# A change to a kernel

A Trainium2 kernel in raw Bass. Each change is traced through the code before it is run; then its result is given, and at the end why.

## The inputs

From the reference program:

~~~python
D_MODEL = 1024
BATCH = 1
SEQ = 1024
DEPTH = 1
GRID_W = 64
CTX_LEN = 256
D_MIX = D_MODEL
D_MLSTM = D_MIX // 2
D_CONV = D_MIX - D_MLSTM
M_HEADS = 4
V_DIM = D_MLSTM // M_HEADS
QK_DIM = V_DIM // 2
D_QK = M_HEADS * QK_DIM
N_GATES = 4 * M_HEADS
CHUNK = 128
CONV_WIDTH = 31
N_EXPERTS = 64
TOP_K = 8
D_EXPERT = D_MODEL // 4
D_SHARED = D_EXPERT
ROUTE_SCALE = 2.5
EXPERT_BLOCK = 128
EPS = 1e-6
IN_SPLITS = (D_QK, 2 * D_QK, 2 * D_QK + D_MLSTM, 2 * D_QK + 2 * D_MLSTM,
             2 * D_QK + 2 * D_MLSTM + N_GATES, 2 * D_QK + 2 * D_MLSTM + N_GATES + D_CONV)
D_IN = 2 * D_QK + 2 * D_MLSTM + N_GATES + 2 * D_CONV
CHUNK_2 = 64
LEFT_CHUNKS = 8
BAND = LEFT_CHUNKS + 1
ATTN_HEADS = 8
HEAD_DIM = 64
D_ATTN = ATTN_HEADS * HEAD_DIM
MAX_REL = 256
REL_FUTURE = CHUNK_2 - 1
N_REL = REL_FUTURE + MAX_REL + 1
D_SSM = D_MODEL // 2
SSM_GROUP = 16
SSM_GROUPS = D_SSM // SSM_GROUP
SSM_STATE = 64
STEP_MIN = 0.001
STEP_MAX = 0.1
N_BRANCH = 2
N_GROUPS = 4
TOP_K_2 = 2
def setup_inputs(seed=0):
    out = dict(first_inputs(seed))
    for name, value in second_inputs(seed + 1).items():
        if name != "x":
            out[name + "_2"] = value
    return out
def setup_inputs(seed=0):
    import zlib
    import numpy as np
    out = dict(_drawn_inputs(seed))
    spreads = {}
    factors = {'conv_ln_b': 2.819,
     'mix_norm_gain_2': 3.657,
     'b_gate_2': 8.0,
     'q_gain_2': 8.0,
     'k_gain_2': 5.985,
     'rel_bias_2': 5.44,
     'ssm_lambda_re_2': 64.0,
     'ssm_log_step_2': 18.887,
     'ssm_b_re_2': 31.728,
     'ssm_b_im_2': 24.624,
     'ssm_c_re_2': 28.848,
     'ssm_c_im_2': 24.952,
     'b_glu_2': 23.275,
     'group_bias_2': 46.705,
     'expert_bias_2': 33.413,
     'ssm_lambda_im_2': 6.289,
     'ffn_norm_gain_2': 4.721}
    for name, (base, spread) in spreads.items():
        noise = np.random.default_rng([zlib.crc32(name.encode()), seed]).standard_normal(out[name].shape)
        drawn = base * np.exp(spread * noise) if base else spread * noise
        out[name] = jnp.asarray(drawn.astype(out[name].dtype))
    for name, factor in factors.items():
        out[name] = (out[name] * factor).astype(out[name].dtype)
    return out
~~~

## The kernel

This version passes the check below. Parts that the changes do not touch are left out, as marked.

~~~python
import math
from contextlib import ExitStack
import concourse.bass as bass
from concourse import mybir
F32 = mybir.dt.float32
F32R = mybir.dt.float32r
I32 = mybir.dt.int32
ACT = mybir.ActivationFunctionType
ALU = mybir.AluOpType
AX_X = mybir.AxisListType.X
P = 128
D = 1024
KD = D // P
T = 1024
NT = T // P
CTX = 256
NC = CTX // P
EPS = 1e-6
NEG = -1.0e30
H1, DK, DV = 4, 64, 128
D_QK, D_V = H1 * DK, H1 * DV
C_QK, C_V, C_O, C_GT = 0, 2 * D_QK, 2 * D_QK + D_V, 2 * D_QK + 2 * D_V
N_GT = 4 * H1
C_GA = C_GT + N_GT
D_CONV = 512
C_GB = C_GA + D_CONV
KC = D_CONV // P
TAPS = 31
GRID = 64
ROWS = T // GRID
PAD = TAPS // 2
STEPS = NC + NT
# ... lines 33 to 35 left out
class Chain:
    def __init__(self, nc, name):
        self.sem, self.n = nc.alloc_semaphore(name), 0
    def then(self, ins):
        self.n += 1
        return ins.then_inc(self.sem, 1)
    def wait(self, eng):
        eng.wait_ge(self.sem, self.n)
# ... lines 44 to 48 left out
def setup(nc, A, out):
    s = State()
    s.nc, s.A, s.out = nc, A, out
    sb = lambda name, shape, dt=F32: nc.alloc_sbuf_tensor(name, shape, dt)
    s.psum = nc.alloc_psum_tensor("psum", [P, 8 * 512], F32)
    s.bank = [s.psum[:, i * 512:(i + 1) * 512] for i in range(8)]
    s.ident = sb("ident", [P, P])
    s.ones = sb("ones", [P, P])
# ... lines 57 to 65 left out
    with nc.sbuf_tensor("x_cut", [P, NT, D], F32) as s.x_cut:
        pass
    s.x = sb("x", [P, NT, D])
    with nc.sbuf_tensor("hT_cut", [P, KD, T], F32) as s.hT_cut:
        pass
    s.hT = sb("hT", [P, KD, T])
    s.x_sums = sb("x_sums", [P, NT])
    s.act_c = Chain(nc, "act_own")
# ... lines 74 to 80 left out
def sem(s, name):
    s.sems.append(s.nc.alloc_semaphore(name))
    return s.sems[-1]
# ... lines 84 to 89 left out
def stage_condition(s):
    nc, A = s.nc, s.A
    with nc.sbuf_tensor("v1", [P, P], F32) as v1, nc.sbuf_tensor("v2", [18, P], F32) as v2, \
            nc.sbuf_tensor("v3", [TAPS * KC, P], F32) as v3, \
            nc.sbuf_tensor("wada", [P, 2, KD, D], F32) as wada, \
            nc.sbuf_tensor("ada_rows", [66, D], F32) as rows:
# ... lines 96 to 199 left out
class LaterSections:
    TILES, KH = 8, KD // 2
    def __init__(self, s, at, slots, products, part, gain_row):
        self.s, self.at, self.slots, self.products, self.part, self.gain_row = s, at, slots, products, part, gain_row
        self.product_ready, self.added = sem(s, "ada_product_ready"), sem(s, "ada_added")
# ... lines 205 to 208 left out
        A, s = self.s.A, self.s
# ... lines 210 to 279 left out
def stage_norm(s, name, src, n_tiles, dst, gain, shift, loaded=None, rows_to=None, sums=None, keep=None, also=None):
    nc = s.nc
    G = min(4, n_tiles)
    with nc.sbuf_tensor(f"{name}_sq", [P, 2, D], F32) as sq, \
            nc.sbuf_tensor(f"{name}_xn", [P, n_tiles, D], F32) as xn, \
            nc.sbuf_tensor(f"{name}_ss", [P, n_tiles], F32) as ss, \
            nc.sbuf_tensor(f"{name}_rs", [P, n_tiles], F32) as rs:
        summed, inverted, rooted = sem(s, f"{name}_summed"), sem(s, f"{name}_inverted"), sem(s, f"{name}_rooted")
        normed, turned, moved_a, moved_v = (sem(s, f"{name}_{x}") for x in ("normed", "turned", "moved_a", "moved_v"))
        with nc.Block() as block:
# ... lines 290 to 321 left out
            def _(dve):
# ... lines 323 to 338 left out
                for i in range(0, KD * n_tiles // G, 2):
# ... lines 340 to 342 left out
                    if shift:
                        dve.tensor_scalar(to, of, gain(k), shift(k), ALU.mult, ALU.add).then_inc(moved_v, 1)
                    else:
                        dve.tensor_scalar(to, of, gain(k), None, ALU.mult).then_inc(moved_v, 1)
            @block.tensor
            def _(pe):
                for i in range(KD * n_tiles // G):
# ... lines 350 to 352 left out
                    if i >= 8:
                        pe.wait_ge((moved_v, moved_a)[i % 2], (i - 8) // 2 + 1)
# ... lines 355 to 358 left out
def project_plan():
    gab = lambda m, between=(): [("gb", m, 0), ("ga", m, 0), *between, ("gb", m, 1), ("ga", m, 1)]
    last = [entry for i, part in enumerate((("gb", 3, 0), ("ga", 3, 0), ("gb", 3, 1), ("ga", 3, 1))) for entry in (part, ("gate", i, 0))]
    v = lambda t0, t1: [(kind, t, 0) for t in range(t0, t1) for kind in ("v", "gt")]
    qk = [("qk", m, n) for n in range(3) for m in range(4) if n < 2 or m >= 2]
    plan = gab(0) + [None]
# ... lines 365 to 371 stand in the diff
    nc, A = s.nc, s.A
    plan = project_plan()
    by_act = ("kt", "gb")
    place = []
    count = {True: 0, False: 0}
# ... lines 377 to 393 stand in the diff
                nc.sbuf_tensor("ada_gain", [P, 2, 512], F32) as gain_row:
            at = [i for i, entry in enumerate(plan) if entry[0] == "ada"]
            slots = [s.x[:, t:t + 2, :].rearrange("p t (a n) -> p (t a) n", n=512) for t in (2, 4)]
            later = LaterSections(s, at, slots, s.x[:, 6, :].rearrange("p (a n) -> p a n", n=512), part, gain_row)
            later.tile_done = tile_done
            parts_at = {at[j] - lead: 2 * j + kh for j in range(len(at)) for kh, lead in ((0, 2), (1, 1))}
            @block.sync
# ... lines 401 to 407 stand in the diff
                weights.load(sp, 1, C_V, "v")
                sp.wait_ge(tile_done, gated[3] + 1)
                weights.load_gates(sp, 1)
                sp.wait_ge(tile_done, last_of["v"] + 1)
                weights.load(sp, 1, C_O, "o")
            @block.tensor
            def _(pe):
                for i, (kind, a, n) in enumerate(plan):
# ... lines 416 to 422 stand in the diff
                    if kind == "ada":
# ... lines 424 to 430 stand in the diff
                            last = pe.matmul(bank[:, 0:N_GT if kind == "gt" else 512], h[:, k], w[:, k],
                                             start=(k == 0), stop=(k == KD - 1))
                    elif kind == "kt":
                        if i == first["kt"]:
                            pe.wait_ge(moved_v, place[last_of["qk"]])
                        for m in range(2):
                            last = pe.transpose(bank[:, m * P:(m + 1) * P], s.qkT[:, 2 + m, a * P:(a + 1) * P], s.ident[:, :])
# ... lines 438 to 449 left out
            def _(dve):
                dve.wait_ge(biases_in, 64)
# ... lines 452 to 454 left out
                def taps(count):
                    nonlocal taps_done
                    for _ in range(min(count, TAPS * (n_sig // 2) - taps_done)):
# ... lines 458 to 460 left out
                        if tap == 0:
                            dve.wait_ge(moved_v, place[gated[2 * m + 1]])
# ... lines 463 to 467 left out
                for i, (kind, a, n) in enumerate(plan):
                    taps({"kt": 1, "gt": 1, "ada": 0, "gate": 0}.get(kind, 4))
# ... lines 470 to 473 left out
                    if kind == "ada":
                        later.finish(dve, a, bank)
                        dve.sem_inc(moved_v, 1)
                        continue
                    if kind == "gate":
                        gates.vector(dve, a, bank)
                        c.wait(dve)
                        dve.sem_inc(moved_v, 1)
                        continue
                    if kind == "qk":
                        width = CTX if n == 2 else 512
                        bias = s.vec[:, VEC["b_qk"] + a:VEC["b_qk"] + a + 1]
                        moved = dve.tensor_scalar(s.qkT[:, a, n * 512:n * 512 + width], bank[:, 0:width], bias,
                                                  DK ** -0.5 if a >= 2 else 1.0, ALU.add, ALU.mult)
                    elif kind == "v":
                        moved = dve.tensor_tensor(s.v_aug[:, a, :, 0:DV], bank[:, :].rearrange("p (h v) -> p h v", h=H1),
# ... lines 490 to 503 stand in the diff
                        taps(TAPS)
                        dve.wait_ge(sig_ready, n_sig + 1)
                        bias = s.vec[:, VEC["b_gab"] + a:VEC["b_gab"] + a + 1]
                        to = s.upad[:, n * ROWS // 2:(n + 1) * ROWS // 2, PAD:PAD + GRID]
                        moved = dve.scalar_tensor_tensor(to, bank[:, :].rearrange("p (r w) -> p r w", w=GRID), bias,
# ... lines 509 to 511 left out
                    moved.then_inc(moved_v, 1)
                    if i == last_of["gt"]:
                        dve.wait_ge(moved_v, place[i])
# ... lines 515 to 518 left out
            def _(act):
                n_sig = 0
                for i, (kind, a, n) in enumerate(plan):
                    if i in parts_at:
                        later.multiply(act, parts_at[i])
                    if i == last_of["gt"]:
# ... lines 525 to 533 stand in the diff
                    act.wait_ge(tile_done, i + 1)
                    if kind == "kt":
                        act.activation(s.k_tok[:, a, :], bank[:, 0:2 * P], ACT.Copy).then_inc(moved_a, 1)
                    else:
                        if n_sig >= 2:
                            act.wait_ge(moved_v, place[gated[n_sig - 2]])
                        bias = s.vec[:, VEC["b_gab"] + 4 + a:VEC["b_gab"] + 5 + a]
                        act.activation(sig[:, n_sig % 2, :], bank[:, :], ACT.Sigmoid, bias=bias).then_inc(moved_a, 1)
                        act.wait_ge(moved_a, place[i])
                        act.sem_inc(sig_ready, 1)
                        n_sig += 1
            @block.gpsimd
            def _(pool):
                c = s.pool_c
                c.then(pool.memset(s.v_aug[:, :, :, DV:DV + 1], 1.0))
                pool.memset(s.upad[:, :, :], 0.0).then_inc(pads_set, 1)
# ... lines 550 to 555 left out
class Gates:
# ... lines 557 to 610 left out
    def vector(self, dve, step, bank):
        s, c, V, flat, ET = self.s, self.s.dve_c, self.V, self.flat, self.ET
        of = lambda i: bank[:, i * P:i * P + NCOL].rearrange("p (j d h) -> p j d h", j=STEPS, d=2)
# ... lines 614 to 622 left out
        elif step == 2:
# ... lines 624 to 638 left out
            dve.sem_inc(self.mt_ready, 1)
        else:
            c.link(dve, dve.tensor_copy(s.NMT[:, :], bank[0:NCOL, 0:P]))
class MixerWeights:
    AT = 196576
    def __init__(self, s):
        self.ring = s.nc.alloc_sbuf_tensor_at("w_ring", [P, 2, KD, 512], F32, offset=self.AT)
        self.w_in = s.A["w_in"][0].rearrange("(k p) n -> p k n", p=P)
        self.ready = {k: sem(s, f"w_{k}_in") for k in ("qk", "v", "gt", "o", "gab0", "gab1")}
    def load(self, sp, slot, c0, name, to=0, n=512):
        for k in range(0, KD, 4):
            sp.dma_start(self.ring[:, slot, k:k + 4, to:to + n], self.w_in[:, k:k + 4, c0:c0 + n]).then_inc(self.ready[name], 16)
# ... lines 651 to 660 left out
    s.mixer_weights = MixerWeights(s)
def mixer_inputs(s):
    nc = s.nc
    sb = lambda name, shape: s.mixer.enter_context(nc.sbuf_tensor(name, shape, F32))
    stage_norm(s, "norm_c", s.ctx_tok, NC, s.hcT, lambda k: s.mod[:, 1, k, 1:2], lambda k: s.mod[:, 0, k, 1:2], s.ctx_in, also=s.mixer_weights.load_first)
    stage_norm(s, "norm_x", s.x, NT, s.hT, lambda k: s.mod[:, 1, k, 0:1], lambda k: s.mod[:, 0, k, 0:1], s.x_in)
    s.gates = sb("gates", [P, STEPS, N_GT])
    s.qkT = sb("qkT", [P, 4, T + CTX])
    s.k_tok = sb("k_tok", [P, STEPS, D_QK])
    s.v_aug = sb("v_aug", [P, STEPS, H1, DV + 1])
    s.sig_o = s.x[:, NT // 2:NT, :].rearrange("p t (a n) -> p (t a) n", a=2)
    s.upad, s.y = sb("upad", [P, ROWS, GRID + 2 * PAD]), sb("conv_y", [P, KC, T])
    s.E, s.EM, s.MX, s.EI, s.EN, s.WS, s.EA = (sb(n, [P, STEPS, 2, H1]) for n in ("E", "EM", "MX", "EI", "EN", "WS", "EA"))
# ... lines 674 to 679 stand in the diff
    pairs = [(j, d, k) for j in range(STEPS) for d in range(2) for k in range(H1 // 2)]
    P0 = NC * H1
    PS = (STEPS - 1) * H1
    NV = len(pairs) - P0
    W = DV + 1
    s.h = s.x[:, 0:NT // 2, :].rearrange("p t (a n) -> p (t a) n", a=2)
# ... lines 686 to 692 stand in the diff
    lanes = lambda i: slice(i * DK, (i + 1) * DK)
    with ExitStack() as stack:
        sb = lambda n, shape: stack.enter_context(nc.sbuf_tensor(n, shape, F32))
        neg_mask, decay, pt = sb("neg_mask", [P, 2, P]), sb("decay", [P, 2, H1, P]), sb("pt", [P, 2, 2, P])
        wv, state, inter, hsum = (sb(n, [P, 2, 2, W]) for n in ("wv", "c_state", "inter", "hsum"))
        dn, EA2 = sb("dn", [P, 2, 2, 2]), sb("EA2", [P, STEPS, 2, H1 // 2])
        of_head, of_group, group_of = sb("of_head", [NCOL, H1]), sb("of_group", [NCOL, 2 * STEPS]), sb("group_of", [NCOL, 2 * STEPS])
# ... lines 700 to 702 left out
        masks_set, maxima_set, maxima_done, masked, exp_ready = (sem(s, f"m_{x}") for x in ("masks_set", "maxima_set", "maxima_done", "masked", "exp_ready"))
        scores_done, pt_ready, wv_ready, local_done, state_moved = (sem(s, f"m_{x}") for x in ("scores_done", "pt_ready", "wv_ready", "local_done", "state_moved"))
# ... lines 705 to 710 stand in the diff
        with nc.Block() as block:
            @block.gpsimd
            def _(pool):
                c = s.pool_c
                for p, (j, d, k) in enumerate(pairs[:PS]):
# ... lines 716 to 723 left out
                    for i in range(2):
                        h = 2 * k + i
                        pool.tensor_scalar(wv[:, p % 2, i, :], s.v_aug[:, tile_of(j, d), h, :], s.WS[:, j, d, h:h + 1],
                                           None, ALU.mult).then_inc(wv_ready, 1)
            @block.tensor
            def _(pe):
                def maxima(g):
                    for i in range(2):
# ... lines 732 to 744 stand in the diff
                        last.then_inc(mean_done, 1)
                for p, (j, d, k) in enumerate(pairs):
                    v = p - P0
                    if v in (-4, -3):
                        n = v + 4
                        for m in range(KC):
                            pe.wait_ge(squared, n * KC + m + 1)
                            last = pe.matmul(s.bank[4 + n][:, :], s.ones[:, :], sqy[:, m, n * N:(n + 1) * N], start=(m == 0), stop=(m == KC - 1))
                        last.then_inc(var_done, 1)
                    if v == 0:
                        pe.wait_ge(centred, 2 * KC)
                    if v == 1:
# ... lines 757 to 764 stand in the diff
                            pe.wait_ge(combined, v - 1)
                        pe.wait_ge(state_moved, p - H1 + 1)
                        for i in range(2):
# ... lines 768 to 779 stand in the diff
                    if p < PS:
                        pe.wait_ge(wv_ready, 2 * (p + 1))
                        if p >= 1:
# ... lines 783 to 791 stand in the diff
                    j, d, _ = pairs[P0 + 2 * g]
                    act.wait_ge(masked, g + 1)
                    for h in range(H1):
                        one = decay[:, g % 2, h, :]
# ... lines 796 to 807 stand in the diff
                    if v >= 2:
                        act.wait_ge(combined, v - 1)
                    for i in range(2):
                        h = 2 * k + i
                        act.activation(inter[:, v % 2, i, :], s.bank[out_banks(v) + i][:, 256:256 + W], ACT.Copy,
# ... lines 813 to 815 left out
                    for t, h in ended[2 * r:2 * r + 2]:
                        act.wait_ge(state_moved, H1 * j)
                        s.act_c.wait(act)
                        square(t, h)
# ... lines 820 to 825 stand in the diff
                        s.act_c.wait(act)
                        square(t, h)
                s.act_c.wait(act)
            @block.vector
            def _(dve):
                c = s.dve_c
                heads = lambda i: s.EA[lanes(i), :, :, :].rearrange("p j d (k i) -> p (j d k) i", i=2)[:, :, i]
# ... lines 833 to 844 left out
                c.wait(dve)
                dve.sem_inc(maxima_set, 1)
# ... lines 847 to 851 left out
                def mask(g):
# ... lines 853 to 856 left out
                    dve.tensor_tensor(decay[:, g % 2, :, :], s.bank[6].rearrange("p (h n) -> p h n", h=H1),
                                      neg_mask[:, d:d + 1, :].to_broadcast([P, H1, P]), ALU.add).then_inc(masked, 1)
                def weights(v):
                    k = pairs[P0 + v][2]
                    dve.wait_ge(exp_ready, 2 * (v + 1))
# ... lines 862 to 868 stand in the diff
                    if v % 2 == 1 and 0 <= v + 1 < NV:
                        mask((v + 1) // 2)
                    if 0 <= v + 1 < NV:
                        weights(v + 1)
                    if v >= 0:
                        dve.wait_ge(inter_ready, 2 * (v + 1))
                        H, D2 = hsum[:, v % 2, :, :], dn[:, v % 2, :, :]
                        dve.tensor_tensor(H, both(out_banks(v))[:, :, 0:W], inter[:, v % 2, :, :], ALU.add).then_inc(combined, 1)
# ... lines 877 to 882 left out
                        first = j < (bwd_tile(t) if not d else t + NC)
                        for i in range(2):
                            h = 2 * k + i
                            to = s.h[:, t, h * DV:(h + 1) * DV]
                            if first:
                                c.then(dve.tensor_scalar(to, H[:, i, 0:DV], D2[:, i, 1:2], None, ALU.mult))
                            else:
                                c.then(dve.scalar_tensor_tensor(to, H[:, i, 0:DV], D2[:, i, 1:2], to, ALU.mult, ALU.add))
# ... lines 891 to 897 stand in the diff
                        dve.wait_ge(var_done, n + 1)
                        dve.tensor_scalar(s.rstd_y[:, n * N:(n + 1) * N], s.bank[4 + n][:, :], 1.0 / D_CONV, EPS,
                                          ALU.mult, ALU.add).then_inc(var_read, 1)
                    if INVERT <= v < INVERT + 2 * KC:
# ... lines 902 to 908 left out
                c.wait(dve)
                dve.sem_inc(out_done, 1)
                dve.wait_ge(y_done, 2 * KC)
def stage_mix(s):
# ... lines 913 to 918 stand in the diff
    with nc.Block() as block:
        @block.tensor
        def _(pe):
            for u in range(NU):
                pe.wait_ge(h_ready, 2 * H1 * (u + 1))
                if u >= 2:
                    pe.wait_ge(moved_v, 2 * (u - 1))
# ... lines 926 to 932 left out
        def _(dve):
            c = s.dve_c
            hs = s.hs[:, :]
            def move(u):
                dve.wait_ge(turned, 2 * u + 1)
                for k in range(2):
                    dve.tensor_scalar(to_hT(u, k), half(u, k), gain(k), None, ALU.mult).then_inc(moved_v, 1)
            c.link(dve, dve.tensor_scalar(hs, hs, 1.0 / DV, EPS, ALU.mult, ALU.add))
# ... lines 941 to 946 stand in the diff
                                             s.sig_o[:, t, cols], ALU.mult, ALU.mult).then_inc(h_ready, 1)
# ... lines 948 to 950 left out
        @block.scalar
# ... lines 952 to 957 stand in the diff
                    g, b = VEC["conv_ln_g"] + m, VEC["conv_ln_b"] + m
                    s.act_c.then(act.activation(s.hT[:, KD // 2 + m, n * N:(n + 1) * N], s.y[:, m, n * N:(n + 1) * N], ACT.Silu,
                                                scale=s.vec[:, g:g + 1], bias=s.vec[:, b:b + 1]))
                act.wait_ge(turned, 2 * u + 2)
                for k in range(2, H1):
                    act.activation(to_hT(u, k), half(u, k), ACT.Copy, scale=gain(k)).then_inc(moved_a, 1)
class Post:
    def __init__(self, s, name, y, post, stack, loaded=None, x_back=None):
# ... lines 966 to 968 left out
        self.ss = stack.enter_context(s.nc.sbuf_tensor(f"{name}_pss", [P, NT], F32))
        self.summed, self.inverted, self.rooted, self.scaled, self.x_summed = (
            sem(s, f"{name}_p_{x}") for x in ("summed", "inverted", "rooted", "scaled", "x_summed"))
        self.added = [sem(s, f"{name}_p_added_{x}") for x in ("v", "p")]
    def scalar(self, act, t):
        one = self.ss[:, t:t + 1]
# ... lines 975 to 977 left out
    def sum_x(self, act, t):
        act.wait_ge(self.added[t % 2], t // 2 + 1)
# ... lines 980 to 982 left out
    def add(self, eng, t):
# ... lines 984 to 989 left out
        eng.tensor_tensor(x, x, self.y[:, t % self.slots, :], ALU.add).then_inc(self.added[t % 2], 1)
    def vector(self, dve, t):
        one = self.ss[:, t:t + 1]
# ... lines 993 to 1003 left out
class OutNorm:
    LAG = 2
    def __init__(self, s, name, stack, src_T, src_low, w_src, x_src, gain, shift, rows_to, keep, router, src_high=None, post=None, bias_src=None, y=None):
        self.s, self.src_T, self.src_low, self.w_src, self.x_src = s, src_T, src_low, w_src, x_src
        self.columns = (gain, shift) if shift else (gain,)
        self.shift, self.rows_to, self.keep, self.router, self.bias_src = shift, rows_to, keep, router, bias_src
        nc = s.nc
        sb = lambda n, shape, dt=F32: stack.enter_context(nc.sbuf_tensor(f"{name}_{n}", shape, dt))
        with nc.sbuf_tensor(f"{name}_w_low", [P, KD, D], F32) as self.w_low:
# ... lines 1013 to 1021 left out
        self.ss, self.sums = sb("ss", [P, NT]), sb("sums", [P, NT])
# ... lines 1023 to 1025 left out
        self.b_in, self.x_in, self.w_cut, self.w_ready, self.src_cut = (new(x) for x in ("b_in", "x_in", "w_cut", "w_ready", "src_cut"))
        self.src_ready = [new(f"src_ready_{x}") for x in ("v", "p")]
        self.spread, self.gain_set, self.shift_set = (new(x) for x in ("spread", "gain_set", "shift_set"))
        self.done, self.moved, self.y_summed, self.y_inverted, self.y_rooted, self.y_scaled = (
            new(x) for x in ("done", "moved", "y_summed", "y_inverted", "y_rooted", "y_scaled"))
        self.added = [new(f"added_{x}") for x in ("v", "p")]
# ... lines 1032 to 1199 left out
        one = sums[:, t:t + 1]
# ... lines 1201 to 1312 left out
        sb = lambda n, shape: stack.enter_context(self.s.nc.sbuf_tensor(n, shape, F32))
# ... lines 1314 to 1318 left out
        A = self.s.A
# ... lines 1320 to 1347 left out
        c.then(dve.match_replace(out=self.rest[:, t, :], in_to_replace=self.top[:, t, :], in_values=self.biased[:, t, :], imm_value=NEG))
# ... lines 1349 to 1368 left out
def stage_dispatch(s, mo, gate, mask, start, idx, row_w, side=None):
    nc = s.nc
    E, K, NB, name = mo.E, mo.K, mo.NB, mo.name
    with nc.sbuf_tensor(f"{name}_key", [P, NT, E], F32) as key, nc.sbuf_tensor(f"{name}_blocks", [P, E], F32) as blocks, \
            nc.sbuf_tensor(f"{name}_before", [P, NT + 1, E], F32) as before, nc.sbuf_tensor(f"{name}_ends", [P, E + 1], F32) as ends, \
            nc.sbuf_tensor(f"{name}_base", [P, E], F32) as base, nc.sbuf_tensor(f"{name}_keys", [P, NT, 8], F32) as keys, \
            nc.sbuf_tensor(f"{name}_dest", [P, NT, K], I32) as dest, nc.sbuf_tensor(f"{name}_pair", [P, NT, K, 3], F32) as pair, \
            nc.sbuf_tensor(f"{name}_hit", [P, E], F32) as hit, nc.sbuf_tensor(f"{name}_tok_i", [P, NT], I32) as tok_i, \
            nc.sbuf_tensor(f"{name}_empty_i", [P, P], I32) as empty_i, nc.sbuf_tensor(f"{name}_empty", [P, P, 3], F32) as empty, \
            nc.sbuf_tensor(f"{name}_back", [P, P, 3], F32) as back:
# ... lines 1379 to 1462 left out
def stage_experts(s, mo, start, idx, row_w):
# ... lines 1464 to 1467 left out
    with ExitStack() as stack:
        sb = lambda n, shape, dt=F32: stack.enter_context(nc.sbuf_tensor(f"{name}_{n}", shape, dt))
# ... lines 1470 to 1483 left out
        added = sem(s, f"{name}_added")
# ... lines 1485 to 1699 left out
        self.w_in, self.gu_done, self.silu_ready, self.hid_ready, self.down_done, self.moved = (
            sem(s, f"sh_{x}") for x in ("w_in", "gu_done", "silu_ready", "hid_ready", "down_done", "moved"))
# ... lines 1702 to 1706 left out
        A = self.s.A
# ... lines 1708 to 1759 left out
    nc, A = s.nc, s.A
# ... lines 1761 to 1811 left out
GRP, SG, SP_ = 32, 16, 64
GG = GRP // 2
# ... lines 1814 to 1825 left out
        self.row = stack.enter_context(s.nc.sbuf_tensor("rext", [H2, REXT + 1], F32))
# ... lines 1827 to 1838 left out
        row, lo, hi = self.row, self.LO, self.LO + N_REL
# ... lines 1840 to 1847 left out
class SsmParameters:
# ... lines 1849 to 1851 left out
        sb = lambda name, shape: stack.enter_context(s.nc.sbuf_tensor(name, shape, F32))
# ... lines 1853 to 1871 left out
        self.ins, self.b_in, self.c_in, self.inputs_ready = (sem(s, f"s_{x}") for x in ("ins", "b_in", "c_in", "inputs_ready"))
# ... lines 1873 to 1896 left out
    def tables(self, pool, tmp):
# ... lines 1898 to 1900 left out
        for d in range(L2 + 1):
            pr, pi = wide(self.PW[:, 0, d, :], SG), wide(self.PW[:, 1, d, :], SG)
            cr, ci = self.CT[:, 0], self.CT[:, 1]
            t0, t1 = part(0, GG, SG), part(1, GG, SG)
# ... lines 1905 to 1919 left out
        A = self.s.A
# ... lines 1921 to 2023 left out
def stage_qkv(s, qT, kT, v_tok, q_tok, k_tok, bias, ssm):
    nc, A = s.nc, s.A
    w_src = A["w_in_2"][0].rearrange("(k p) n -> p k n", p=P)
    toks = (q_tok, k_tok, v_tok)
    with nc.sbuf_tensor("w2_ring", [P, 2, KD, 512], F32) as ring, nc.sbuf_tensor("qk_ss", [P, 2, NT * H2], F32) as ss:
        w_ready = [sem(s, f"a_w{i}") for i in range(3)]
        done, copied_v, copied_a, squared, inverted, rooted = (sem(s, f"a_{x}") for x in ("done", "copied_v", "copied_a", "squared", "inverted", "rooted"))
        normed, turned, moved_v, moved_a = (sem(s, f"a_{x}") for x in ("normed", "turned", "moved_v", "moved_a"))
# ... lines 2032 to 2128 left out
class Attention:
# ... lines 2130 to 2132 left out
        sb = lambda name, shape: stack.enter_context(s.nc.sbuf_tensor(name, shape, F32))
        self.lg, self.pr, self.prT = sb("lg", [P, 2, KEYS]), sb("pr", [P, 2, KEYS]), sb("prT", [P, 2, 2, KEYS])
        self.least, self.sums = sb("least", [P, 2]), sb("sums_a", [P, 2, H2])
# ... lines 2136 to 2138 left out
        self.turned_a, self.turned_v, self.moved_a, self.moved_v = (sem(s, f"t_{x}") for x in ("turned_a", "turned_v", "moved_a", "moved_v"))
# ... lines 2140 to 2148 left out
    def score(self, pe, p):
# ... lines 2150 to 2153 left out
        for a in range(0, n, 512):
            w = min(512, n - a)
            for h in range(2):
                lanes = slice(h * HD, h * HD + HD)
# ... lines 2158 to 2295 left out
        at = Attention(s, stack, qT, kT, v_tok, bias, yT)
# ... lines 2297 to 2310 left out
def attention2(s, yT, ssm):
    nc = s.nc
    s.gain_q_set = sem(s, "gain_q_set")
    with ExitStack() as ctx:
        sb = lambda name, shape: ctx.enter_context(nc.sbuf_tensor(name, shape, F32))
# ... lines 2316 to 2318 left out
        k_tok = s.x[:, NT // 2:NT, :].rearrange("p t (a n) -> p (t a) n", a=2)
# ... lines 2320 to 2328 left out
def stage_ssm(s, t, yT):
    nc, A = s.nc, s.A
# ... lines 2331 to 2359 left out
    with nc.Block() as block:
# ... lines 2361 to 2391 left out
        def _(pe):
            for i in range(0, GRP // 2, 4):
                for a in range(4):
                    for two in range(2):
                        x = i + a + two * GG
                        g = bank_group(x)
                        lanes = slice(two * SP_, two * SP_ + SP_)
# ... lines 2399 to 2440 left out
            def outputs(m):
                pe.wait_ge(within_moved, m + 5)
                pe.wait_ge(sp_ready, m // 2 + 1)
                for a in range(4):
                    for r in range(2):
                        for two in range(2):
                            x = 4 * m + a + two * GG
                            g = bank_group(x)
                            lanes = slice(two * SP_, two * SP_ + SP_)
# ... lines 2450 to 2568 left out
        sb = lambda name, shape: ctx.enter_context(nc.sbuf_tensor(name, shape, F32))
# ... lines 2570 to 2574 left out
def stage_branches(s, yaT, ysT, mT):
    nc, A = s.nc, s.A
    with nc.sbuf_tensor("h_high", [P, KD, T], F32) as h_high, nc.sbuf_tensor("gw_high", [P, 2, KD, 2, P], F32) as w_high, \
            nc.sbuf_tensor("wb_ring", [P, 2, KD, P], F32) as wb, \
            nc.sbuf_tensor("branch_sig", [P, 2, 2, 512], F32) as sig, nc.sbuf_tensor("branch_tmp", [P, 2, 512], F32) as tmp:
# ... lines 2580 to 2671 left out
        sb = lambda n, shape: stack.enter_context(self.s.nc.sbuf_tensor(n, shape, F32))
# ... lines 2673 to 2676 left out
        self.el, self.sums = sb("el", [P, NT, E2]), sb("sums2", [P, 3, NT])
    def load(self, sp):
        A, w, b, NL, w_in = self.s.A, self.w, self.b, self.NL, self.w_in
# ... lines 2680 to 2704 left out
        b, lg, pg, rest, top, find, gm, eg, off, el, sums = (self.b, self.lg, self.pg, self.rest, self.top, self.find, self.gm, self.eg,
                                                             self.off, self.el, self.sums)
        to_exp, exped = self.to_exp, self.exped
        one = lambda x, n: x.rearrange("p (t o) -> p t o", o=1).to_broadcast([P, NT, n])
# ... lines 2709 to 2748 left out
    nc, A = s.nc, s.A
# ... lines 2750 to 2764 left out
def block2(s):
    nc, A = s.nc, s.A
# ... lines 2767 to 2769 left out
    with ExitStack() as merged:
# ... lines 2771 to 2775 left out
        with nc.sbuf_tensor("mT_cut", [P, KD, T], F32) as mT_cut:
# ... lines 2777 to 2808 left out
~~~

## The check

Each version is built for the chip and then run in the instruction-level simulator with its race detector on. The run must end, and the outputs must be finite and agree with the reference within bounds. A version can fail by a data race, a semaphore race, a deadlock, NaN or inf, wrong values, a read of memory that it has not written, or a refusal by the build. The simulator fills memory that was never written with NaN and refuses most reads of bytes that still belong to an earlier tile. The race detector takes semaphore waits and drains, with what follows from them, as order. Queue order serves between TensorE's matmuls and transposes, except in the row-tile case below; on another engine it does not order a compute instruction's write after an earlier compute instruction's read, whatever the distance. It also counts as data races, when nothing orders them, two engines on one PSUM bank and 32-partition quadrant, reads included; two matmuls from different row tiles of one tiling mode into one bank and quadrant; and two Pool instructions in which different Q7 cores both read or both write the same 16 partitions, the cores being counted from each operand's start partition. A wait on an engine's compute instruction covers its earlier compute instructions. Most reads of SBUF or PSUM bytes last written under another tensor's name are refused, padding included.

## Change 1, to the kernel above

~~~diff
--- before.py
+++ after.py
@@ -365,7 +365,7 @@
     for i in range(0, 8, 2):
         plan += qk[i:i + 2] + [None]
     plan += qk[8:] + gab(1, [None]) + v(0, 1) + [None] + v(1, 3) + [None] + v(3, STEPS // 2) + gab(2) + v(STEPS // 2, STEPS) + last
-    plan += [("o", t, 0) for t in range(NT)] + [("kt", t, 0) for t in range(STEPS)]
+    plan += [("kt", t, 0) for t in range(STEPS)]
     places = [i for i, entry in enumerate(plan) if entry is None]
     return [entry or ("ada", places.index(i), 0) for i, entry in enumerate(plan)]
 def stage_project(s):
@@ -377,17 +377,17 @@
     for kind, _, _ in plan:
         count[kind in by_act] += 1
         place.append(count[kind in by_act])
-    first = {kind: min(i for i, p in enumerate(plan) if p[0] == kind) for kind in ("qk", "v", "kt", "gt", "o", "ga", "gb")}
-    last_of = {kind: max(i for i, p in enumerate(plan) if p[0] == kind) for kind in ("qk", "v", "kt", "gt", "o", "ga", "gb")}
+    first = {kind: min(i for i, p in enumerate(plan) if p[0] == kind) for kind in ("qk", "v", "kt", "gt", "ga", "gb")}
+    last_of = {kind: max(i for i, p in enumerate(plan) if p[0] == kind) for kind in ("qk", "v", "kt", "gt", "ga", "gb")}
     gated = [i for i, entry in enumerate(plan) if entry[0] == "ga"]
     with nc.sbuf_tensor("b_gt", [P, 2, N_GT], F32) as b_gt:
         weights, ring, w_ready = s.mixer_weights, s.mixer_weights.ring, s.mixer_weights.ready
         w_in = A["w_in"][0].rearrange("(k p) n -> p k n", p=P)
         biases_in = sem(s, "biases_in")
         tile_done, moved_v, moved_a = sem(s, "proj_tile_done"), sem(s, "proj_moved_v"), sem(s, "proj_moved_a")
-        o_added, sig_ready, pads_set = sem(s, "o_added"), sem(s, "sig_ready"), sem(s, "pads_set")
+        sig_ready, pads_set = sem(s, "sig_ready"), sem(s, "pads_set")
         gates = Gates(s)
-        b_v, b_o = s.x[:, 0, 0:512], s.x[:, 0, 512:1024]
+        b_v = s.x[:, 0, 0:512]
         sig = s.x[:, 1, :].rearrange("p (b n) -> p b n", b=2)
         with nc.Block() as block, nc.sbuf_tensor("w_gt", [P, KD, N_GT], F32) as w_gt, \
                 nc.sbuf_tensor("ada_part", [P, 2, 512], F32) as part, \
@@ -401,7 +401,7 @@
             def _(sp):
                 sp.dma_start(w_gt[:, :, :], w_in[:, :, C_GT:C_GT + N_GT]).then_inc(w_ready["gt"], 16)
                 sp.dma_start(b_v, A["b_in"][0:1, C_V:C_V + 512].to_broadcast([P, 512])).then_inc(biases_in, 16)
-                sp.dma_start(b_o, A["b_in"][0:1, C_O:C_O + 512].to_broadcast([P, 512])).then_inc(biases_in, 16)
+                sp.dma_start(s.b_o[:, :], A["b_in"][0:1, C_O:C_O + 512]).then_inc(biases_in, 16)
                 sp.dma_start(b_gt[:, 0, :], A["b_in"][0:1, C_GT:C_GT + N_GT].to_broadcast([P, N_GT])).then_inc(biases_in, 16)
                 sp.dma_start(b_gt[:, 1, :], A["b_gate"].rearrange("a b h -> a (b h)").to_broadcast([P, N_GT])).then_inc(biases_in, 16)
                 sp.wait_ge(tile_done, last_of["qk"] + 1)
@@ -416,7 +416,7 @@
                     bank = s.bank[i % 8]
                     if i >= 8:
                         pe.wait_ge(moved_a if plan[i - 8][0] in by_act else moved_v, place[i - 8])
-                    if kind in ("qk", "v", "gt", "o") and i == first[kind]:
+                    if kind in ("qk", "v", "gt") and i == first[kind]:
                         pe.wait_ge(w_ready[kind], 16 if kind == "gt" else 32)
                     if (kind, n) == ("gb", 0) and a in (0, 2):
                         pe.wait_ge(w_ready[f"gab{a // 2}"], 64)
@@ -424,7 +424,7 @@
                         last = later.tensor(pe, a, bank)
                     elif kind == "gate":
                         last = gates.tensor(pe, a, bank)
-                    elif kind in ("v", "gt", "o"):
+                    elif kind in ("v", "gt"):
                         h = s.hcT[:, :, (a - NT) * P:(a - NT + 1) * P] if a >= NT else s.hT[:, :, a * P:(a + 1) * P]
                         w = w_gt[:, :, :] if kind == "gt" else ring[:, 1]
                         for k in range(KD):
@@ -490,14 +490,6 @@
                                                   b_v.rearrange("p (h v) -> p h v", h=H1), ALU.add)
                     elif kind == "gt":
                         moved = dve.tensor_tensor(s.gates[:, a, :], bank[:, 0:N_GT], b_gt[:, 0, :], ALU.add)
-                    elif kind == "o":
-                        if i == first["o"]:
-                            dve.wait_ge(later.added, 2 * later.KH * later.TILES)
-                        c.then(dve.tensor_tensor(s.sig_o[:, a, :], bank[:, :], b_o, ALU.add))
-                        c.wait(dve)
-                        moved = dve.sem_inc(moved_v, 1)
-                        dve.sem_inc(o_added, 1)
-                        continue
                     else:
                         if n_sig == 0:
                             dve.wait_ge(pads_set, 1)
@@ -525,9 +517,6 @@
                         gates.scalar_logs(act)
                     if (kind, a) == ("gate", 3):
                         gates.scalar_exps(act)
-                    if kind == "o":
-                        act.wait_ge(o_added, a + 1)
-                        s.act_c.then(act.activation(s.sig_o[:, a, :], s.sig_o[:, a, :], ACT.Sigmoid))
                     if kind not in by_act:
                         continue
                     bank = s.bank[i % 8]
@@ -674,6 +663,7 @@
     s.M = sb("M", [P, STEPS + 1, 2, H1])
     s.NMT = sb("NMT", [NCOL, P])
     s.hs = sb("hs", [P, NT * H1])
+    s.b_o = sb("b_o", [1, 512])
     stage_project(s)
 def stage_mlstm(s):
     nc = s.nc
@@ -686,7 +676,9 @@
     tile_of = lambda j, d: bwd_tile(j) if d else fwd_tile(j)
     finished = lambda j: [t for t in range(NT) if max(t + NC, STEPS - 1 - t) == j]
     N, INVERT, SCALE = 512, 0, 2 * KC + 4
-    sqy = s.hT[:, 0:KC, :]
+    sqy = s.x[:, NT // 2:NT, :]
+    w_o = s.mixer_weights.ring[:, 1]
+    local = s.bank[1][:, 0:W]
     s.rstd_y = s.hcT.rearrange("p k c -> p (k c)")[:, 1024:1024 + T]
     halves = [(n, m) for n in range(2) for m in range(KC)]
     piece = lambda i: s.rstd_y[:, i * P:(i + 1) * P]
@@ -705,6 +697,7 @@
         num_done, inter_ready, combined = (sem(s, f"m_{x}") for x in ("num_done", "inter_ready", "combined"))
         mean_done, centred, squared, var_done, var_read = (sem(s, f"y_{x}") for x in ("mean_done", "centred", "squared", "var_done", "var_read"))
         y_inv, y_root, y_done, out_done = (sem(s, f"y_{x}") for x in ("inv", "root", "done", "out_done"))
+        o_done, o_moved = sem(s, "m_o_done"), sem(s, "m_o_moved")
         sq = sb("m_sq", [P, P])
         both = lambda first: s.psum[:, first * 512:(first + 2) * 512].rearrange("p (i n) -> p i n", i=2)
         out_banks = lambda v: 2 + 2 * (v % 2)
@@ -732,13 +725,24 @@
                         last = pe.matmul(s.bank[6].rearrange("p (h n) -> p h n", h=H1), R(group_of[:, NC * 2 + g:NC * 2 + g + 1]).to_broadcast([NCOL, P]),
                                          R(NM4[i][:, :, :]), start=(i == 0), stop=(i == 1))
                     last.then_inc(maxima_done, 1)
-                def scores(v):
+                def scores(v, i):
                     j, d, k = pairs[P0 + v]
                     t0 = tile_of(j, d) * P
-                    for i in range(2):
-                        last = pe.matmul(s.bank[i][:, 0:P], s.qkT[lanes(i), 2 + k, t0:t0 + P], s.qkT[lanes(i), k, t0:t0 + P],
-                                         start=True, stop=True)
-                    last.then_inc(scores_done, 1)
+                    last = pe.matmul(s.bank[0][:, i * P:(i + 1) * P], s.qkT[lanes(i), 2 + k, t0:t0 + P], s.qkT[lanes(i), k, t0:t0 + P],
+                                     start=True, stop=True)
+                    if i == 1:
+                        last.then_inc(scores_done, 1)
+                def gate_product(i):
+                    t, k = divmod(i, KD)
+                    if k == 0:
+                        if t == 0:
+                            pe.wait_ge(s.mixer_weights.ready["o"], 32)
+                        else:
+                            pe.wait_ge(o_moved, t)
+                        pe.matmul(s.bank[7][:, :], s.ones[0:1, :], s.b_o[:, :], start=True, stop=False)
+                    last = pe.matmul(s.bank[7][:, :], s.hT[:, k, t * P:(t + 1) * P], w_o[:, k], start=False, stop=(k == KD - 1))
+                    if k == KD - 1:
+                        last.then_inc(o_done, 1)
                 for n, m in halves:
                     last = pe.matmul(s.bank[2 + n][:, :], s.ones[:, :], s.y[:, m, n * N:(n + 1) * N], start=(m == 0), stop=(m == KC - 1))
                     if m == KC - 1:
@@ -757,8 +761,9 @@
                         pe.wait_ge(var_read, 2)
                     if v == -1:
                         pe.wait_ge(maxima_set, 1)
+                        scores(0, 0)
                         maxima(0)
-                        scores(0)
+                        scores(0, 1)
                     if v >= 0:
                         t0, bank = tile_of(j, d) * P, out_banks(v)
                         if v >= 2:
@@ -768,12 +773,13 @@
                             pe.matmul(s.bank[bank + i][:, 256:256 + W], s.qkT[lanes(i), k, t0:t0 + P], state[lanes(i), d, k, :],
                                       start=True, stop=True)
                         pe.wait_ge(pt_ready, v + 1)
-                        if v + 1 < NV:
-                            scores(v + 1)
                         for i in range(2):
+                            if v + 1 < NV:
+                                scores(v + 1, i)
                             last = pe.matmul(s.bank[bank + i][:, 0:W], pt[:, v % 2, i, :], s.v_aug[:, tile_of(j, d), 2 * k + i, :],
                                              start=True, stop=True)
                         last.then_inc(num_done, 1)
+                        gate_product(2 * v)
                         if v % 2 == 0 and v + 2 < NV:
                             pe.wait_ge(masked, v // 2 + 1)
                             maxima(v // 2 + 1)
@@ -783,9 +789,11 @@
                             pe.wait_ge(state_moved, p)
                         for i in range(2):
                             h = 2 * k + i
-                            last = pe.matmul(s.bank[7][lanes(i), 0:W], s.k_tok[:, tile_of(j, d), h * DK:(h + 1) * DK],
+                            last = pe.matmul(local[lanes(i), :], s.k_tok[:, tile_of(j, d), h * DK:(h + 1) * DK],
                                              wv[:, p % 2, i, :], start=True, stop=True)
                         last.then_inc(local_done, 1)
+                    if v >= 0:
+                        gate_product(2 * v + 1)
             @block.scalar
             def _(act):
                 def exps(g):
@@ -796,12 +804,17 @@
                         act.activation(one, one, ACT.Exp, bias=s.E[:, j, d, h:h + 1]).then_inc(exp_ready, 1)
                 def square(t, h):
                     s.act_c.then(act.activation(sq[:, :], s.h[:, t, h * DV:(h + 1) * DV], ACT.Square, accum_out=s.hs[:, t * H1 + h:t * H1 + h + 1]))
+                def move_gate(t):
+                    act.wait_ge(o_done, t + 1)
+                    act.activation(s.sig_o[:, t, :], s.bank[7], ACT.Copy).then_inc(o_moved, 1)
                 for i, (n, m) in enumerate(halves):
                     act.wait_ge(centred, i + 1)
                     act.activation(sqy[:, m, n * N:(n + 1) * N], s.y[:, m, n * N:(n + 1) * N], ACT.Square).then_inc(squared, 1)
                 exps(0)
                 for v in range(NV):
                     j, d, k = pairs[P0 + v]
+                    if v % 4 == 0 and v:
+                        move_gate(v // 4 - 1)
                     if v % 2 == 1 and v + 1 < NV:
                         exps(v // 2 + 1)
                     act.wait_ge(num_done, v + 1)
@@ -820,6 +833,7 @@
                     if v == SCALE - 2:
                         act.wait_ge(y_inv, 2 * KC)
                         act.activation(s.rstd_y, s.rstd_y, ACT.Sqrt).then_inc(y_root, 1)
+                move_gate(NT - 1)
                 act.wait_ge(out_done, 1)
                 for t in finished(STEPS - 1):
                     for h in range(H1):
@@ -862,7 +876,7 @@
                     dve.wait_ge(scores_done, v + 1)
                     if v >= 2:
                         dve.wait_ge(num_done, v - 1)
-                    dve.tensor_tensor(pt[:, v % 2, :, :], both(0)[:, :, 0:P], decay[:, v // 2 % 2, 2 * k:2 * k + 2, :],
+                    dve.tensor_tensor(pt[:, v % 2, :, :], s.bank[0][:, 0:2 * P].rearrange("p (i n) -> p i n", i=2), decay[:, v // 2 % 2, 2 * k:2 * k + 2, :],
                                       ALU.mult).then_inc(pt_ready, 1)
                 for p, (j, d, k) in enumerate(pairs):
                     v = p - P0
@@ -891,7 +905,7 @@
                     if p < PS:
                         dve.wait_ge(local_done, p + 1)
                         C = state[:, d, k, :]
-                        dve.scalar_tensor_tensor(C, C, EA2[:, j, d, k:k + 1], s.bank[7][:, 0:W],
+                        dve.scalar_tensor_tensor(C, C, EA2[:, j, d, k:k + 1], local,
                                                  ALU.mult, ALU.add).then_inc(state_moved, 1)
                     if v in (-2, -1):
                         n = v + 2
@@ -913,6 +927,7 @@
     nc = s.nc
     N, NU = 512, NT // 2
     h_inv, h_root, h_ready, turned, moved_v, moved_a = (sem(s, f"x_{x}") for x in ("h_inv", "h_root", "h_ready", "turned", "moved_v", "moved_a"))
+    sig_ready = sem(s, "x_sig_ready")
     half = lambda u, k: s.bank[4 + 2 * (u % 2) + k // 2][:, (k % 2) * 2 * P:(k % 2 + 1) * 2 * P]
     to_hT = lambda u, k: s.hT[:, k, u * 2 * P:(u + 1) * 2 * P]
     gain = lambda k: s.vec[:, VEC["norm_g"] + k:VEC["norm_g"] + k + 1]
@@ -941,6 +956,7 @@
             dve.reciprocal(hs, hs).then_inc(h_inv, 1)
             dve.wait_ge(h_root, 1)
             for t in range(NT):
+                dve.wait_ge(sig_ready, t + 1)
                 for h in range(H1):
                     cols = slice(h * DV, (h + 1) * DV)
                     dve.scalar_tensor_tensor(s.h[:, t, cols], s.h[:, t, cols], s.hs[:, t * H1 + h:t * H1 + h + 1],
@@ -952,6 +968,8 @@
         def _(act):
             act.wait_ge(h_inv, 1)
             act.activation(s.hs[:, :], s.hs[:, :], ACT.Sqrt).then_inc(h_root, 1)
+            for t in range(NT):
+                act.activation(s.sig_o[:, t, :], s.sig_o[:, t, :], ACT.Sigmoid).then_inc(sig_ready, 1)
             for u in range(NU):
                 for i in (2 * u, 2 * u + 1):
                     n, m = divmod(i, KC)
~~~

### Trace

1. Hunks in order.
- `project_plan`: the eight `("o", t, 0)` entries go; ten `kt` entries follow `last` directly.
- `stage_project` setup: `first`/`last_of` lose "o"; `o_added` goes; `b_o` leaves `s.x[:, 0, 512:1024]`.
- The bias DMA now writes `s.b_o`, `[1, 512]`.
- PE, DVE and ACT branches for "o" go, with waits on `later.added` and `o_added`.
- `mixer_inputs`: new `s.b_o`.
- `stage_mlstm`: `sqy` moves from `s.hT` to `s.x[:, 4:8]`; `w_o` is ring slot 1; `local` is bank 1; semaphores `o_done`, `o_moved`.
- PE: scores for both heads go in bank 0, columns 0-127 and 128-255, one head at a time; `gate_product` accumulates in bank 7; state products go in bank 1.
- ACT: `move_gate` copies bank 7 to `s.sig_o`.
- DVE: reads the new score and local places.
- `stage_mix`: ACT applies Sigmoid in place, `sig_ready`; DVE waits on it.

2. Plan counts. `place` is built from the plan itself, and PE waits `place[i - 8]` for bank `i % 8`, so shortening the plan keeps the counts consistent. The "ada" entries all lie before `last`, so `parts_at` keeps its indices. Four bias DMAs of 16 still give `biases_in` 64.

3. Do the conv taps still finish? There are 31 taps per `m`. `taps(TAPS)` before each `ga` completes earlier groups. After `ga 3,1` the old plan gave a gate (0), eight "o" at the default 4 (32), and ten `kt` at 1 (10): 42, enough for 31. The new tail gives 10. The remaining 21 need a closing `taps` after the loop, and lines 515 to 518 are left out. The printed lines neither show nor exclude it; this stays a risk, with wrong conv output as its consequence.

4. Removed waits. `dve.wait_ge(later.added, ...)` protected `s.x[:, 4:8]` from an early sigmoid input. The next writer of that region is now ACT's `sqy` write in the mlstm block, after the project block ends. The `kt` work touches only `s.qkT`, `s.ident`, `s.k_tok` and banks. The lost wait has no reader left inside the block.

5. Weights for "o". `weights.load(sp, 1, C_O, "o")` still waits for `last_of["v"] + 1` and issues two DMAs, k = 0 and 4, giving 32. `gate_product(0)` waits for 32, the full count. Bytes: the ring starts at 196576, slot 1 at 212960, ending at 229344, below 229376. Does anything in mlstm overwrite slot 1? No printed line does. The allocation total cannot be formed; growth is 2 KiB for `b_o`, offset by nothing else large.

6. `s.b_o` is written by DMA on partition 0. DVE waits 64 in the project block, and PE reads it a block later. The bias matmul has K=1: `s.ones[0:1, :]` is [1,128], `s.b_o` is [1,512], output [128,512], exactly one bank. Both operands start at partition 0. The variance is scaled later by `1.0 / D_CONV`, consistent with `ones` holding 1.0, so the bias arrives unscaled.

7. Accumulation in bank 7. The bias has `start=True`, the eight products `start=False`. The Trainium skill's PSUM page says a first matmul clears the written bits of its bank and quadrants, and later ones add where bits are set. Other groups meanwhile use banks 0 to 6, so none clears bank 7. The old user of bank 7, the state product, moved to bank 1, which scores have vacated.

8. Counts. `NV = 40 - 8 = 32`; each `v` issues products 2v and 2v+1, 64 in all, eight tiles of eight. Tile 0 spans v=0..3; `o_done` becomes 1 at the end of v=3. ACT at v=4 runs `move_gate(0)`; PE at v=4 reaches product 8, tile 1, and waits `o_moved` 1. Middle: v=16, `move_gate(3)` waits 4, set at the end of v=15. Last: v=28 moves tile 6; after the loop tile 7 waits 8, set at v=31.

9. Does ACT's wait at v=4 close a cycle? PE's end of v=3 needs `pt_ready` 4, `wv_ready`, and `state_moved` p, from DVE's previous pair. DVE's `weights(4)` needs exps(2), issued by ACT at v=3, before the move. PE waits for `o_moved` only after `num_done` for v=4. All needed signals precede ACT's wait, so no cycle forms.

10. `sqy` and `sig_o` share bytes. PE reads `sqy` at v=-4 and -3. ACT first overwrites at v=4 after `o_done` 1, whose wait covers PE's earlier reads. `sqy` is `[128, 4, 1024]`, matching `[m, n * N...]`. Leaving `s.hT` intact is what the gate product needs; no printed mlstm line writes it.

11. Scores in one bank. Head 0 uses rows 0-63, head 1 rows 64-127, both writing 128 output partitions of bank 0. The PSUM page warns that two row tiles of one mode into one bank and quadrant collide. Are they adjacent? At v≥0 the order is score 0, the `pt` product of K=128, score 1, second product. At v=-1, `maxima(0)` lies between, with K=NCOL, 10·2·4=80 by its step, direction and head columns, more than 64 rows. The intervening full-height matmul shares rows with both tiles and is in another mode, so queue order links score 0 to it and it to score 1. Between score 1 of v and score 0 of v+1 stands `pt_ready`, which depends on `scores_done`. The bias matmul with one row is alone in its mode on bank 7.

12. Readers of bank 0. DVE waits `scores_done` v+1, incremented only at i=1, covering i=0. PE overwrites only after `pt_ready` v+1. Score 1's `start=True` clears bits but not head 0's data. The rearranged view is [P,2,128], matching `pt` and `decay`.

13. Bank 1. PE writes lanes 0-63 and 64-127 with K=128, then `local_done`; DVE reads 129 columns after it, and PE waits `state_moved` p before the next. Ordered.

14. `stage_mix`. ACT's Sigmoid reads what its own Copy wrote one block earlier; DVE reads tile t after `sig_ready` t+1. ACT issues `h_root` first and waits for nothing DVE holds back. Silu writes `s.hT` only after the mlstm block, past the gate products' reads.

15. Weighing. No fault is certain. The riskiest new access is the paired score writes in bank 0, closed by the interleaved `pt[:, v % 2, i, :]` product. The open points are the tap tail behind left-out lines and unseen users of the ring. The printed lines forecast a pass; failing that, wrong values from missing taps or a race on bank 0.

Verdict before the run: it passes the check (chance of passing: 74 in 100).

### Result

The version failed with a data race.

~~~text
PsumBankConflict: PSUM bank conflict (core 0): PE WRITE(psum) and the earlier PE WRITE(psum) both use PSUM bank 0, partitions 0-31, and nothing orders them: the earlier instruction is PE instruction #569 and engine PE is only synchronized with PE instructions through #566. PSUM collision: two Tensor Engine matmuls from different row tiles (stationary operands at SBUF partitions 0 and 64, tiling mode 64x128) write the same PSUM bank quadrant (partitions 0-127 and 0-127) without ordering. The PE array runs different row tiles of one tiling mode concurrently; on trn2 this is NRT error 1004 (PSUM_COLLISION) at 4 or more fp32 columns per matmul and silently wrong sums at 1-2 columns.
Prior Instruction I-2125 :  PE Matmult wait:S[m_maxima_set]>=1 out=[dt.float32@psum_set:[[4096, 128], [1, 128]]] in=[dt.float32@qkT_set:[[5120, 64], [1, 128]], dt.float32@qkT_set+2560:[[5120, 64], [1, 128]]] start_tensor_calc=True stop_tensor_calc=True tile_size=(64, 128) tile_position=(0, 0) 
Current Instruction I-2128 :  PE Matmult out=[dt.float32@psum_set+128:[[4096, 128], [1, 128]]] in=[dt.float32@qkT_set+327680:[[5120, 64], [1, 128]], dt.float32@qkT_set+330240:[[5120, 64], [1, 128]]] start_tensor_calc=True stop_tensor_calc=True tile_size=(64, 128) tile_position=(64, 0)  update:S[m_scores_done]++1
~~~

## Trying a fix

Both writes are scores of step 0 at v = -1. I-2125 is `scores(0, 0)`, rows 0-63, tile position (0, 0); I-2128 is `scores(0, 1)`, rows 64-127, tile position (64, 0). Both run in mode 64x128 into bank 0, at columns 0 and 128. The change moved head 1 there from bank 1. Only the two matmuls of `maxima(0)` stand between, and PE is ordered with itself only through #566 while the prior write is #569, so step 11's claim that an intervening matmul orders the tiles fails. The later pairs, parted by one `pt` product, have the same slip. A repair can supply a wait on head 0's completion before head 1. Placed in `scores`, it covers every pair; counting both heads on `scores_done` needs no new semaphore.

~~~diff
--- before.py
+++ after.py
@@ -727,10 +727,11 @@
                     last.then_inc(maxima_done, 1)
                 def scores(v, i):
+                    if i == 1:
+                        pe.wait_ge(scores_done, 2 * v + 1)
                     j, d, k = pairs[P0 + v]
                     t0 = tile_of(j, d) * P
                     last = pe.matmul(s.bank[0][:, i * P:(i + 1) * P], s.qkT[lanes(i), 2 + k, t0:t0 + P], s.qkT[lanes(i), k, t0:t0 + P],
                                      start=True, stop=True)
-                    if i == 1:
-                        last.then_inc(scores_done, 1)
+                    last.then_inc(scores_done, 1)
                 def gate_product(i):
                     t, k = divmod(i, KD)
@@ -874,5 +875,5 @@
                     k = pairs[P0 + v][2]
                     dve.wait_ge(exp_ready, 2 * (v + 1))
-                    dve.wait_ge(scores_done, v + 1)
+                    dve.wait_ge(scores_done, 2 * (v + 1))
                     if v >= 2:
                         dve.wait_ge(num_done, v - 1)
~~~

Head 0 raises `scores_done` to 2v + 1, PE waits for that before head 1 raises it to 2v + 2, and DVE reads at that count. `pt_ready` orders the next pair after the read. The awaited matmul is always issued first, so no cycle arises. Remaining risks are an unseen waiter on `scores_done`, the tap tail of step 3, and a later fault in the gate products; the first two rest on left-out lines, so a pass is likely. Chance of passing: 84 in 100.

The patched version passed the check.

The pass confirms that waiting for head 0 before head 1 closes the race, and that the tap tail and unseen waiters brought no failure; the patched version was not run on a chip. It removes the race that the check reports and keeps the change. No run tested the pairs parted by a `pt` product alone. A wait between the heads was not the only possible repair: head 1 could return to bank 1, if it waited for `state_moved` before its score and the state product waited for the `pt_ready` of that score before writing `local`. That form was not run.

## Why change 1 failed

The case turns on the check's rule that queue order serves between TensorE's matmuls and transposes except across row tiles of one tiling mode in one bank and quadrant. `lanes(0)` and `lanes(1)` are two row tiles of one mode, and each score covers all 128 partitions, so separate columns do not help. Before the change `s.bank[i]` gave each head its own bank.

On a chip, the PSUM page says that colliding row tiles of one mode raise error 1004. It gives no measurement with a full-height matmul in between, so harm for this exact order is unclear.

The trace in hindsight. Step 11 quoted the right hazard, then held that "queue order links score 0 to it and it to score 1". That chains two queue-order links into an order across row tiles of one tiling mode in one bank and quadrant, the one case between TensorE's matmuls and transposes where the check does not accept queue order. Looking for a wait between `scores(0, 0)` and `scores(0, 1)` would have shown none: `scores_done` rose only at `i == 1`, and PE never waited for it.

Step 15 repeated the mistake by calling the interleaved `pt` product the closing line. Step 3 left the 21 remaining taps as a risk; the patched version keeps the shortened plan and passed, so that risk did not produce a failure.

To carry over. When a change puts matmuls from different row tiles of one tiling mode into one PSUM bank and quadrant, look for a semaphore wait or a drain that orders the later one after the earlier, directly or through other engines; this checker does not accept an intervening full-height matmul as order.
